# A change to a kernel

A Trainium2 kernel in Tile for eight cores. Each change is traced through the code before it is run; then its result is given, and at the end why.

## The inputs

From the reference program:

~~~python
D_MODEL = 1024
BATCH = 1
SEQ = 512
DEPTH = 2
GRID_W = 64
CTX_LEN = 256
EPS = 1e-6
CONV_DIM = 512
CONV_WIDTH = 31
MLSTM_HEADS = 4
MLSTM_QK = 64
MLSTM_V = 128
MLSTM_CHUNK = 64
AB_SIZES = (CONV_DIM, CONV_DIM, MLSTM_HEADS * MLSTM_QK, MLSTM_HEADS * MLSTM_QK,
            MLSTM_HEADS * MLSTM_V, MLSTM_HEADS * MLSTM_V, 4 * MLSTM_HEADS)
AB_IN = sum(AB_SIZES)
AB_OUT = CONV_DIM + MLSTM_HEADS * MLSTM_V
MLA_HEADS = 16
MLA_Q_LORA = 512
MLA_KV_LORA = 256
MLA_NOPE = 64
MLA_ROPE = 32
MLA_V = 64
MLA_QK = MLA_NOPE + MLA_ROPE
MLA_IN = MLA_Q_LORA + MLA_KV_LORA + MLA_ROPE
ROPE_BASE = 10000.0
ATTN_BLOCK = 128
FFN_DIM = 2816
FFN_CONV_WIDTH = 3
kernel_name = 'hybrid_conformer_mlstm_mla_prefix_dit'
~~~

The reference program's inputs, by name, type and shape, before any split over the cores:

~~~text
x: bfloat16 [1, 512, 1024]
c: bfloat16 [1, 1024]
ctx: bfloat16 [1, 256, 1024]
c_ctx: bfloat16 [1024]
ada_w: bfloat16 [2, 1024, 6144]
ada_b: bfloat16 [2, 6144]
ab_w_in: bfloat16 [1, 1024, 2576]
ab_gate_bias: bfloat16 [1, 16]
ab_conv_w: bfloat16 [1, 31, 512]
ab_conv_b: bfloat16 [1, 512]
ab_ln_g: bfloat16 [1, 512]
ab_ln_b: bfloat16 [1, 512]
ab_head_gain: bfloat16 [1, 512]
ab_w_out: bfloat16 [1, 1024, 1024]
mla_w_in: bfloat16 [1, 1024, 800]
mla_q_norm: bfloat16 [1, 512]
mla_kv_norm: bfloat16 [1, 256]
mla_w_uq: bfloat16 [1, 512, 1536]
mla_w_ukv: bfloat16 [1, 256, 2048]
mla_q_gain: bfloat16 [1, 96]
mla_k_gain: bfloat16 [1, 96]
mla_w_out: bfloat16 [1, 1024, 1024]
ffn_w_in: bfloat16 [2, 1024, 5632]
ffn_conv_w: bfloat16 [2, 3, 2816]
ffn_conv_b: bfloat16 [2, 2816]
ffn_w_out: bfloat16 [2, 2816, 1024]
~~~

## The kernel

This version passes the check below. Parts that the changes do not touch are left out, as marked.

~~~python
from contextlib import ExitStack
import numpy as np
import ml_dtypes
import concourse.bass as bass
from concourse import mybir
from concourse.kernels.custom_comms import mesh
BF = mybir.dt.bfloat16
F32 = mybir.dt.float32
F16 = mybir.dt.float16
ACT = mybir.ActivationFunctionType
ALU = mybir.AluOpType
AX = mybir.AxisListType
# ... lines 13 to 16 left out
def input_shard_spec():
    return {
# ... lines 19 to 21 left out
        "mla_w_uq": (None, None, MESH),
        "mla_w_ukv": (None, None, MESH),
# ... lines 24 to 26 left out
def _tables():
    t = {}
    p = np.arange(128)
    t["identf"] = np.eye(128, dtype=np.float32)
    t["identb"] = np.eye(128).astype(ml_dtypes.bfloat16)
    sgn = np.array([1, -1])
    tri = np.zeros((2, 128, 128), np.float32)
    inb = np.zeros((2, 128, 128), np.float32)
    big = np.zeros((2, 128, 4, 512), np.float32)
    for d in range(2):
        s = sgn[d]
        tri[d] = ((p[None, :] - p[:, None]) * s >= 0)
        inb[d] = np.where((p[:, None] - p[None, :]) * s >= 0, 0.0, NEG)
        for q in range(4):
            big[d, :, q, :] = np.where((np.arange(512)[None, :] - (128 * q + p[:, None])) * s >= 0, 0.0, NEG)
    order = [[0, 1, 2, 3, 4, 5], [1, 0, 5, 4, 3, 2]]
    p01 = np.zeros((2, 6, 6), np.float32)
# ... lines 44 to 46 left out
            for b2 in range(6):
                p01[d, b, b2] = 1.0 if pos[b2] < pos[b] else 0.0
    pneg = np.where(p01 > 0, 0.0, NEG).astype(np.float32)
    dt = np.concatenate([
        tri, inb,
        np.broadcast_to(p01.reshape(2, 1, 36), (2, 128, 36)),
        np.broadcast_to(pneg.reshape(2, 1, 36), (2, 128, 36)),
    ], axis=2).astype(np.float32)
    t["dirtab"] = dt
    t["bigmask"] = big.reshape(2, 128, 2048).astype(ml_dtypes.bfloat16)
    half = 16
    inv = (10000.0 ** (-np.arange(0, half, 2, dtype=np.float32) / half)).astype(np.float32)
    n = np.arange(512)
    row, col = (n // 64).astype(np.float32), (n % 64).astype(np.float32)
    ang = np.concatenate([row[:, None] * inv, col[:, None] * inv], axis=-1)
# ... lines 62 to 68 stand in the diff
        rk[r, :, 0, 32:] = C[:, 64 * r:64 * r + 64]
        rk[r, :, 1, 32:] = S[:, 64 * r:64 * r + 64]
    t["ropek"] = rk
    R = np.zeros((96, 96), np.float32)
    for i in range(16):
# ... lines 74 to 82 stand in the diff
    nc = tc.nc
    tab = {k: nc.inline_tensor(v, name="tab" + k) for k, v in _tables().items()}
    pid = nc.sync.partition_id()
    head = pid // 2
    dirn = pid % 2
    def nosync(later, earlier, why):
        tc.add_manual_dep(later.ins, earlier.ins.name, mybir.DependencyInfo(
            mybir.DependencyClass.NoSync, mybir.DependencyReason.DATA), reason=why)
    with tc.sbuf_pool(name="w", bufs=1) as wp, tc.sbuf_pool(name="wk", bufs=1) as wk, \
            tc.sbuf_pool(name="rot", bufs=2) as rot, ExitStack() as scope, tc.psum_pool(name="ps", bufs=4) as pp:
        def ps2(name="pp"):
            return pp.tile([128, 2, 512], F32, name=name, tag="pp")
        ld = nc.sync.dma_start
        lda = nc.scalar.dma_start
# ... lines 97 to 100 left out
        def collective(out, in_, stream=None, **kind):
            reducing = "reduce" in kind
            with tc.collective(replica_groups=GROUPS, shared_outs=[out], shared_ins=[in_] if reducing else [], sems=1, stream=stream) as cc:
                (recv,) = cc.sems
                inc = cc.remote_dma_broadcast_einops(out, in_, remote_sem=recv, **kind)
                trig = cc.last_trigger
                cc.wait_inc(recv, inc, acquire=[out], acquire_for_writing=[in_] if reducing else [])
            return trig
        chain = {"on": False, "last": None}
        def _strict(fn):
            def run(*a, **k):
                i = fn(*a, **k)
                if chain["on"]:
                    if chain["last"] is not None:
                        nosync(i, chain["last"], "tensor engine order")
                    chain["last"] = i
# ... lines 117 to 120 left out
        ld(out=xo[32:96, :], in_=ins["x"][0][bass.ds(pid * 64, 64), :])
        ld(out=xo[0:32, :], in_=ins["ctx"][0][bass.ds(pid * 32, 32), :])
        crow = wp.tile([16, 128], BF, name="crow")
        lda(out=crow[0:8, :], in_=ins["c"][0].rearrange("(k p) -> k p", p=128))
        lda(out=crow[8:16, :], in_=ins["c_ctx"][:].rearrange("(k p) -> k p", p=128))
        identb = wp.tile([128, 128], BF, name="identb")
        lda(out=identb[:], in_=tab["identb"][:, :])
        identh = wp.tile([128, 128], F16, name="identh")
        nc.vector.tensor_copy(identh[:], identb[:])
        ada01 = wp.tile([128, 8, 2, 128], BF, name="ada01")
        for ch in range(2):
            ld(out=ada01[:, :, ch, :], in_=ins["ada_w"][0].rearrange("(k p) n -> p k n", p=128)[:, :, bass.ds(pid * 128 + 1024 * ch, 128)])
        adab01 = wp.tile([1, 2, 128], BF, name="adab01")
        ld(out=adab01[:], in_=ins["ada_b"][0:1, :].rearrange("o (c n) -> o c n", n=1024)[:, 0:2, bass.ds(pid * 128, 128)])
        xc = s1.tile([96, 8, 128], BF, name="xc")
        ld(out=xc[32:96], in_=ins["x"][0].rearrange("(r t) n -> t r n", t=64)[:, :, bass.ds(pid * 128, 128)])
        ld(out=xc[0:32], in_=ins["ctx"][0].rearrange("(r t) n -> t r n", t=32)[:, :, bass.ds(pid * 128, 128)])
        wab = wp.tile([128, 8, 450], BF, name="wab")
        abw = ins["ab_w_in"][0].rearrange("(k p) n -> p k n", p=128)
        for dst, src, n in ((448, dirn * 8 + head + 2560, 1), (449, dirn * 8 + head + 2564, 1), (320, head * 128 + 1536, 128),
                            (192, head * 64 + 1024, 64), (256, head * 64 + 1280, 64)):
            ld(out=wab[:, :, dst:dst + n], in_=abw[:, :, bass.ds(src, n)])
        gbias = wp.tile([128, 2], BF, name="gbias")
        for i in range(2):
            ld(out=gbias[:, i:i + 1], in_=ins["ab_gate_bias"][0:1, bass.ds(dirn * 8 + head + 4 * i, 1)].to_broadcast([128, 1]))
        dirt = wp.tile([128, 328], F32, name="dirt")
        ld(out=dirt[:], in_=tab["dirtab"][bass.ds(dirn, 1), :, :].rearrange("o p n -> (o p) n"))
        identf = wp.tile([128, 128], F32, name="identf")
        ld(out=identf[:], in_=tab["identf"][:, :])
# ... lines 150 to 153 left out
        W = {}
        def load_ffn(L):
            wi = wp.tile([128, 8, 2, 352], BF, name=f"fwi{L}", tag="fwi")
            wo = wp.tile([128, 3, 1024], BF, name=f"fwo{L}", tag="t8" if L else "fwo0")
            fwi.append(wi)
            fwo.append(wo)
            ds = []
            for g in range(2):
                ds.append(ld(out=wi[:, :, g, :], in_=ins["ffn_w_in"][L].rearrange("(k p) n -> p k n", p=128)[:, :, bass.ds(pid * 352 + 2816 * g, 352)]))
            ds.append(ld(out=wo[:, 0:2, :], in_=ins["ffn_w_out"][L][0:256, :].rearrange("(k p) n -> p k n", p=128)))
            ds.append(ld(out=wo[0:96, 2, :], in_=ins["ffn_w_out"][L][256:352, :]))
            return ds
        def load_g1(after):
            ds = []
            for dst, src in ((0, pid * 64 + 512), (64, pid * 64 + 2048), (128, pid * 64)):
                ds.append(ld(out=wab[:, :, dst:dst + 64], in_=abw[:, :, bass.ds(src, 64)]))
            big = wp.tile([128, 4, 512], BF, name="big")
            ds.append(ld(out=big[:].rearrange("p a b -> p (a b)"), in_=tab["bigmask"][bass.ds(dirn, 1), :, :].rearrange("o p n -> (o p) n")))
            ada0 = wp.tile([128, 8, 512], BF, name="ada0", tag="t8")
            ds.append(ld(out=ada0[:], in_=ins["ada_w"][0].rearrange("(k p) n -> p k n", p=128)[:, :, bass.ds(pid * 512 + 2048, 512)]))
            ada1 = wp.tile([128, 8, 768], BF, name="ada1", tag="t12")
            ds.append(ld(out=ada1[:], in_=ins["ada_w"][1].rearrange("(k p) n -> p k n", p=128)[:, :, bass.ds(pid * 768, 768)]))
            adab = wp.tile([1, 1280], BF, name="adab")
            ds.append(ld(out=adab[:, 0:512], in_=ins["ada_b"][0:1, bass.ds(pid * 512 + 2048, 512)]))
            ds.append(ld(out=adab[:, 512:1280], in_=ins["ada_b"][1:2, bass.ds(pid * 768, 768)]))
            abwo = wp.tile([128, 8, 1024], BF, name="abwo", tag="wo")
            ds.append(ld(out=abwo[:], in_=ins["ab_w_out"][0].rearrange("(k p) n -> p k n", p=128)))
            ds += load_ffn(0)
            for d in ds:
                gate(d, after)
            W.update(big=big, ada0=ada0, ada1=ada1, adab=adab, abwo=abwo)
        def load_g2(after):
            ds = []
            mwi = wp.tile([128, 8, 800], BF, name="mwi", tag="t12")
            ds.append(ld(out=mwi[:], in_=ins["mla_w_in"][0].rearrange("(k p) n -> p k n", p=128)))
            wuq = wp.tile([128, 4, 192], BF, name="wuq")
            ds.append(ld(out=wuq[:], in_=ins["mla_w_uq"][0].rearrange("(k p) n -> p k n", p=128)))
# ... lines 191 to 202 stand in the diff
            W.update(mwi=mwi, wuq=wuq, wukv=wukv, ropeq=ropeq, ropek=ropek, rT=rT, rT2=rT2)
        def load_g3(after):
            ds = []
            mwo = wp.tile([128, 8, 1024], BF, name="mwo", tag="wo")
            ds.append(ld(out=mwo[:], in_=ins["mla_w_out"][0].rearrange("(k p) n -> p k n", p=128)))
            for d in ds:
                gate(d, after)
            W.update(mwo=mwo)
        def load_g4(after):
            for d in load_ffn(1):
# ... lines 213 to 220 stand in the diff
        nc.vector.memset(epst[:], EPS)
        lnsc = wp.tile([128, 1], F32, name="lnsc")
        nc.vector.memset(lnsc[:], float(-0.5 * np.log(96.0)))
        nc.scalar.preload_act_table_set("natural_log_exp_and_others")
        act = nc.scalar.activation
        V = nc.vector
        def rstd(out, ssum, n, rows=128, bias=0.0):
            act(out, ssum, ACT.Ln, scale=1.0 / n, bias=epst[0:rows, :])
# ... lines 229 to 238 stand in the diff
        rstd(rso_[:], rso_[:], 1024, rows=96)
        rsa = s1.tile([96, 8], F32, name="rsa")
        collective(rsa[:].rearrange("p (r o) -> p r o", o=1), rso_[:], repeat="R p f -> S p R f", stream="mods")
        cs = s1.tile([16, 128], F32, name="cs")
        act(cs[:], crow[:], ACT.Exp, scale=-1.0)
        V.tensor_scalar(cs[:], cs[:], 1.0, None, op0=ALU.add)
        V.reciprocal(cs[:], cs[:])
        csb = s1.tile([16, 128], F16, name="csb")
        V.tensor_tensor(csb[:], cs[:], crow[:], op=ALU.mult)
        pt = pp.tile([128, 1024], F16, name="ptc", tag="pp")
        transpose(pt[:, 0:16], csb[:], identh[0:16, 0:16])
        scT = wp.tile([128, 2, 8], F16, name="scT")
        V.tensor_copy(scT[:].rearrange("p a b -> p (a b)"), pt[:, 0:16])
        pm = ps2()
        for ch in range(2):
            for k in range(8):
                matmul(pm[:, 0, 2 * ch:2 * ch + 2], lhsT=ada01[:, k, ch, :], rhs=scT[:, :, k], start=k == 0, stop=False)
            matmul(pm[:, 0, 2 * ch:2 * ch + 2], lhsT=adab01[:, ch, :], rhs=onesb[0:1, 0:2], start=False, stop=True)
        mod0 = wp.tile([128, 2, 2], F32, name="mod0")
        V.tensor_copy(mod0[:, 0, :], pm[:, 0, 0:2])
        V.tensor_scalar(mod0[:, 1, :], pm[:, 0, 2:4], 1.0, None, op0=ALU.add)
        xn = s1.tile([96, 8, 128], F16, name="xn")
        for r in range(8):
            if r % 2 == 0:
                act(xn[:, r, :], xc[:, r, :], ACT.Copy, scale=rsa[:, r:r + 1])
            else:
                V.tensor_scalar(xn[:, r, :], xc[:, r, :], rsa[:, r:r + 1], None, op0=ALU.mult)
        vrow = s1.tile([64, 128], BF, name="vrow")
        nc.vector.memset(vrow[:], 0.0)
        ld(out=vrow[0:4, :], in_=ins["ab_ln_g"][0].rearrange("(k p) -> k p", p=128))
        ld(out=vrow[4:8, :], in_=ins["ab_ln_b"][0].rearrange("(k p) -> k p", p=128))
# ... lines 270 to 280 stand in the diff
        for L in range(2):
            o = VB + 12 * L
            lda(out=vrow[o:o + 6, :], in_=ins["ffn_conv_w"][L][:, 0:256].rearrange("i (m n) -> i m n", n=128))
            lda(out=vrow[o + 6:o + 9, 0:96], in_=ins["ffn_conv_w"][L][:, 256:352])
            lda(out=vrow[o + 9:o + 11, :], in_=ins["ffn_conv_b"][L][0:256].rearrange("(m n) -> m n", n=128))
            lda(out=vrow[o + 11:o + 12, 0:96], in_=ins["ffn_conv_b"][L:L + 1, 256:352])
        ptx = pp.tile([128, 8, 96], F16, name="ptx", tag="pp")
        for r in range(8):
            transpose(ptx[:, r, :], xn[:, r, :], identh[0:96, 0:96])
        h0 = s1.tile([128, 768], F16, name="h0")
        V.tensor_scalar(h0[:, 0:256].rearrange("p (r t) -> p r t", t=32), ptx[:, :, 0:32], mod0[:, 1, 1:2], mod0[:, 0, 1:2], op0=ALU.mult, op1=ALU.add)
        last_h = V.tensor_scalar(h0[:, 256:768].rearrange("p (r t) -> p r t", t=64), ptx[:, :, 32:96], mod0[:, 1, 0:1], mod0[:, 0, 0:1], op0=ALU.mult, op1=ALU.add)
        hT0 = wk.tile([128, 8, 768], F16, name="hT0", tag="A0")
        trig0 = collective(hT0[:], h0[:], repeat="R p f -> S p R f")
        load_g1(trig0)
        big, adab, ada0, ada1, abwo = (W[k] for k in ("big", "adab", "ada0", "ada1", "abwo"))
# ... lines 297 to 299 left out
        chain["on"] = True
# ... lines 301 to 306 left out
        def proj(c0, n):
            p = ps2()
# ... lines 309 to 311 left out
        warm(10)
# ... lines 313 to 317 left out
        for half in range(2):
            p = ps2()
# ... lines 320 to 325 left out
            V.tensor_tensor(gt[:, 3 * half:3 * half + 3, :], v3[:, :, 128:130], gb[:].unsqueeze(1).to_broadcast([128, 3, 2]), op=ALU.add)
            nc.scalar.copy(vt1[:, 3 * half:3 * half + 3, 0:128], v3[:, :, 0:128])
# ... lines 328 to 339 left out
        for pz in range(2):
            nc.gpsimd.tensor_tensor(cw[:, :, pz, :], dm[:].unsqueeze(1).to_broadcast([128, 16, 64]),
                                    wT[:, :, pz].unsqueeze(2).to_broadcast([128, 16, 64]), op=ALU.mult)
# ... lines 343 to 345 left out
        xT = wp.tile([128, 8, 96], F32, name="xT")
# ... lines 347 to 350 left out
        act(tmp6[:], tmp6[:], ACT.Exp, scale=-1.0)
        act(tmp6[:], tmp6[:], ACT.Ln, bias=1.0)
# ... lines 353 to 355 left out
        V.tensor_tensor(x36[:], lf[:].unsqueeze(1).to_broadcast([128, 6, 6]), p01.rearrange("p (a b) -> p a b", a=6), op=ALU.mult)
        V.tensor_reduce(X6[:], x36[:], axis=AX.X, op=ALU.add)
        qT = s1.tile([64, 768], F16, name="qT")
        kT = s1.tile([64, 768], F16, name="kT")
        pqk = ps2()
        proj_lat(pqk, 192, 128)
        nc.scalar.copy(qT[:, 256:768], pqk[0:64, 0, :])
        nc.scalar.mul(kT[:, 256:768], pqk[64:128, 0, :], 0.125)
        pB = ps2()
# ... lines 365 to 370 left out
        def bcast_rows(col):
            p = ps2()
# ... lines 373 to 378 left out
        nc.scalar.copy(qT[:, 0:256], pqk[0:64, 1, 0:256])
# ... lines 380 to 383 left out
        for b in range(6):
            src = pa[:, 0, 128 * (b - 2):128 * (b - 1)] if b >= 2 else pa[:, 1, 128 * b:128 * b + 128]
# ... lines 386 to 408 left out
        vt = wp.tile([128, 64], F32, name="vt")
# ... lines 410 to 457 left out
        for pz in range(2):
            rr = slice(64 * pz, 64 * pz + 64)
# ... lines 460 to 497 left out
        collective(modr[:].rearrange("p r a b -> p r (a b)"), modm[:].rearrange("p a b -> p (a b)"), repeat="R p f -> S p R f", stream="mods")
        mods = wp.tile([128, 2, 48, 2], F32, name="mods")
        V.tensor_copy(mods[:, 0, 16:48, :].rearrange("p (r m) s -> p r m s", m=4), modr[:, :, 0:4, :])
        V.tensor_copy(mods[:, 1, :, :].rearrange("p (r m) s -> p r m s", m=6), modr[:, :, 4:10, :])
        for L, c in ((0, 4), (1, 1), (1, 4)):
            V.tensor_scalar(mods[:, L, 8 * c:8 * c + 8, :], mods[:, L, 8 * c:8 * c + 8, :], 1.0, None, op0=ALU.add)
        uT = s1.tile([128, 4, 96], F16, name="uT")
        so = s1.tile([128, 4, 96], F16, name="so")
# ... lines 506 to 510 left out
        act(usq[:], uT[:], ACT.Square)
        hs = s1.tile([128, 4, 96], F32, name="hs", tag="kT")
        V.tensor_tensor(hs[:], Q[:, 0:8:2, 0, :], Q[:, 1:8:2, 0, :], op=ALU.add)
        hsq = s1.tile([128, 4, 96], BF, name="hsq")
        act(hsq[:], hs[:], ACT.Square)
        pl = ps2()
        for m in range(4):
            matmul(pl[:, 0, 0:96], lhsT=onesb[:], rhs=uT[:, m, :], start=m == 0, stop=m == 3)
        for m in range(4):
            matmul(pl[:, 1, 0:96], lhsT=onesb[:], rhs=usq[:, m, :], start=m == 0, stop=m == 3)
        ph = ps2()
        matmul(ph[:, 0, 0:384], lhsT=onesb[:], rhs=hsq[:].rearrange("p a b -> p (a b)"), start=True, stop=True)
        warm(8)
        mu = s1.tile([128, 96], F32, name="mu")
        var = s1.tile([128, 96], F32, name="var")
        V.tensor_scalar(mu[:], pl[:, 0, 0:96], 1.0 / 512, None, op0=ALU.mult)
        V.tensor_tensor(var[:], mu[:], mu[:], op=ALU.mult)
        V.scalar_tensor_tensor(var[:], pl[:, 1, 0:96], 1.0 / 512, var[:], op0=ALU.mult, op1=ALU.subtract)
# ... lines 529 to 532 left out
        rstd(hr[:].rearrange("p a b -> p (a b)"), ph[:, 0, 0:384], 128)
        silu_set = nc.scalar.preload_act_table_set("silu_and_others")
        nosync(silu_set, rstd(var[:], var[:], 1), "table order")
        mix = s1.tile([128, 8, 96], F16, name="mix", tag="xn")
        V.tensor_tensor(un[:], un[:], var[:].unsqueeze(1).to_broadcast([128, 4, 96]), op=ALU.mult)
        for m in range(4):
            last_si = act(mix[:, m, :], un[:, m, :], ACT.Silu, scale=vt[:, m:m + 1], bias=vt[:, 4 + m:5 + m])
# ... lines 540 to 542 left out
        V.tensor_tensor(hs[:], hs[:], hr[:], op=ALU.mult)
        for m in range(4):
            V.scalar_tensor_tensor(mix[:, 4 + m, :], hs[:, m, :], vt[:, 8 + m:9 + m], so[:, m, :], op0=ALU.mult, op1=ALU.mult)
        def out_proj(w, rhs_list, WT):
            p = (ps2(), ps2())
            for f in range(8):
                o = p[f // 4][:, f // 4, (f % 4) * WT:(f % 4) * WT + WT]
# ... lines 550 to 552 left out
        def segs(WT):
            return ((1, 0, 32), (0, 32, 64)) if WT == 96 else ((0, 0, 64),)
        def resid_psum(xin, p, L, c, WT):
            t = wk.tile([128, 8, 96], F32, name="rtmp", tag="rtmp")
            for bank in range(2):
                y = p[bank][:, bank, 0:4 * WT].rearrange("p (f t) -> p f t", t=WT)
                fs = slice(4 * bank, 4 * bank + 4)
                for s, o, w in segs(WT):
                    V.tensor_tensor(t[:, fs, o:o + w], y[:, :, o:o + w], mod(L, c, s, w, 4 * bank, 4), op=ALU.mult)
                V.tensor_tensor(xin[:, fs], xin[:, fs], t[:, fs, 0:WT], op=ALU.add)
        def resid_sb(xin, r, L, c, WT, f0, nf):
            t = wk.tile([128, 2, 96], F32, name="rtq", tag="rtq")
            for s, o, w in segs(WT):
                V.tensor_tensor(t[:, 0:nf, o:o + w], r[:, :, o:o + w], mod(L, c, s, w, f0, nf), op=ALU.mult)
            V.tensor_tensor(xin, xin, t[:, 0:nf, 0:WT], op=ALU.add)
        def modnorm(xin, L, c, WT, out, step=4):
            sq = wk.tile([128, 8, 96], BF, name="sq", tag="sq")
            t = wk.tile([128, 8, 96], F32, name="rtmp", tag="rtmp")
            p = ps2()
            for f0 in range(0, 8, step):
                fs = slice(f0, f0 + step)
                act(sq[:, fs, 0:WT], xin[:, fs], ACT.Square)
                for s, o, w in segs(WT):
                    V.tensor_tensor(t[:, fs, o:o + w], xin[:, fs, o:o + w], mod(L, c + 1, s, w, f0, step), op=ALU.mult)
                for f in range(f0, f0 + step):
                    matmul(p[:, 0, 0:WT], lhsT=onesb[:], rhs=sq[:, f, 0:WT], start=f == 0, stop=f == 7)
            rr = wk.tile([128, 96], F32, name="rr", tag="rr")
            rstd(rr[:, 0:WT], p[:, 0, 0:WT], 1024)
            for f0, nf, eng in ((0, 1, nc.gpsimd), (1, 3, V), (4, 2, nc.gpsimd), (6, 2, V)):
                fs = slice(f0, f0 + nf)
                eng.tensor_tensor(t[:, fs, 0:WT], t[:, fs, 0:WT], rr[:, 0:WT].unsqueeze(1).to_broadcast([128, nf, WT]), op=ALU.mult)
                for s, o, w in segs(WT):
                    eng.tensor_tensor(out[:, fs, o:o + w], t[:, fs, o:o + w], mod(L, c, s, w, f0, nf), op=ALU.add)
        y = out_proj(abwo, [mix[:, k, :] for k in range(8)], 96)
        chain["on"] = False
        resid_psum(xT[:], y, 0, 2, 96)
        def ffn(L, xin, WT):
            hm = wk.tile([128, 8, 96], F16, name=f"hm{L}")
            modnorm(xin, L, 3, WT, hm)
            hT = []
            for hf in range(2):
                h = wk.tile([128, 8, 4, WT], F16, name=f"hT{L + 1}{hf}", tag=f"A{hf}")
                hh = hm[:, 4 * hf:4 * hf + 4, 0:WT]
                trigF = collective(h[:].rearrange("p r f t -> p r (f t)"), hh.rearrange("p f t -> p (f t)") if WT == 96 else hh,
                                   repeat="R p f -> S p R f" if WT == 96 else "R p f t -> S p R (f t)", stream=f"ag{hf}")
                hT.append(h)
# ... lines 599 to 605 stand in the diff
            msz = (128, 128, 96)
            last = None
            for mt in range(3):
                n = msz[mt]
                cg = [vt[0:n, o0 + (2 * i + mt if mt < 2 else 6 + i):o0 + (2 * i + mt if mt < 2 else 6 + i) + 1] for i in range(3)]
                cb = vt[0:n, o0 + 9 + mt:o0 + 10 + mt]
                pg, pv = ps2(), ps2()
                for hf in range(2):
                    for bank, ntok, w, o in sg_:
                        for g, p in ((0, pg), (1, pv)):
                            for k in range(4 * hf, 4 * hf + 4):
                                matmul(p[0:n, bank, 0:ntok], lhsT=fwi[L][:, k, g, 128 * mt:128 * mt + n], rhs=hT[hf][:, :, k % 4, o:o + w], start=k == 0, stop=k == 7)
                for bank, ntok, w, o in sg_:
                    t = rot.tile([128, 512], F32, name="cv")
                    g = pg[0:n, bank, 0:ntok]
                    act(t[0:n, 0:ntok], g, ACT.Identity, scale=cg[1], bias=cb)
                    V.scalar_tensor_tensor(t[0:n, 1:ntok], g[:, 0:ntok - 1], cg[0], t[0:n, 1:ntok], op0=ALU.mult, op1=ALU.add)
                    V.scalar_tensor_tensor(t[0:n, 0:ntok - 1], g[:, 1:ntok], cg[2], t[0:n, 0:ntok - 1], op0=ALU.mult, op1=ALU.add)
# ... lines 624 to 626 left out
                    V.tensor_tensor(actT[0:n, mt, a0:a0 + ntok], pv[0:n, bank, 0:ntok], ge[0:n, 0:ntok], op=ALU.mult)
# ... lines 628 to 630 left out
            for hf in range(4):
                RSI = wk.tile([128, 8, 2, WT], F16, name=f"rsi{L}{hf}", tag=f"B{hf}")
                RSO = wk.tile([128, 2, WT], F16, name=f"rso{L}{hf}")
                for f2 in range(2):
                    f = 2 * hf + f2
                    p = ps2()
                    for bank, ntok, w, o in sg_:
                        a0 = 0 if bank == 0 else 512
                        for mt in range(3):
                            n = msz[mt]
                            matmul(p[:, bank, 0:ntok], lhsT=fwo[L][0:n, mt, 128 * f:128 * f + 128], rhs=actT[0:n, mt, a0:a0 + ntok], start=mt == 0, stop=mt == 2)
                        src = p[:, bank, 0:ntok].rearrange("p (r t) -> p r t", t=w)
                        if bank == 0 and f % 2 == 0:
                            nc.scalar.copy(RSI[:, :, f2, o:o + w], src)
                        else:
                            V.tensor_copy(RSI[:, :, f2, o:o + w], src)
                collective(RSO[:], RSI[:], reduce="R p S f t -> S p f t", op=ALU.add, stream=f"rs{hf % 2}")
                rso.append(RSO)
            for hf in range(4):
# ... lines 650 to 779 stand in the diff
        xl = wp.tile([128, 8, 64], F32, name="xl")
        V.tensor_copy(xl[:], xT[:, :, 32:96])
        resid_psum(xl[:], y, 1, 2, 64)
        ffn(1, xl[:], 64)
        xb = s2.tile([128, 8, 64], BF, name="xb")
        V.tensor_copy(xb[:], xl[:])
        pf = pp.tile([128, 8, 128], BF, name="pf", tag="pp")
        for f in range(8):
            transpose(pf[0:64, f, :], xb[:, f, :], identb[:])
        fo = s2.tile([128, 512], BF, name="fo")
        for hf in range(2):
            V.tensor_copy(fo[64 * hf:64 * hf + 64, :].rearrange("p (f n) -> p f n", f=4), pf[0:64, 4 * hf:4 * hf + 4, :])
        FA = wk.tile([128, 8, 512], BF, name="FA", tag="C")
        mesh.tile_mesh_allgather_device(tc, FA[:], fo[:], "R p f -> S p R f", replica_groups=GROUPS)
        ov = outs[0][0].rearrange("(r t) n -> t r n", t=64)
        for hf in range(2):
            nc.sync.dma_start(out=ov[:, :, 512 * hf:512 * hf + 512], in_=FA[64 * hf:64 * hf + 64, :, :])
~~~

## The check

Each version is built for the chip and then run in the instruction-level simulator with its race detector on. The run must end, and the outputs must be finite and agree with the reference within bounds. A version can fail by a data race, a semaphore race, a deadlock, NaN or inf, wrong values, a read of memory that it has not written, or a refusal by the build. The simulator fills memory that was never written with NaN and refuses most reads of bytes that still belong to an earlier tile. Tile gives a tile its slot at its first write; tiles of one tag take their slots in the order in which the code first writes them, while other ready work may be reordered; a deadlock over slots is found when the kernel is built.

## Change 1, to the kernel above

~~~diff
--- before.py
+++ after.py
@@ -62,7 +62,10 @@
     c, s = np.cos(ang), np.sin(ang)
     C = np.repeat(c.T, 2, axis=0).astype(np.float32)
     S = np.repeat(s.T, 2, axis=0).astype(np.float32)
-    t["ropeq"] = np.stack([C, S], axis=1).astype(np.float16)
+    rq = np.zeros((96, 2, 512), np.float32)
+    for h in range(2):
+        rq[64 * h:64 * h + 32] = np.stack([C, S], axis=1)
+    t["ropeq"] = rq.astype(np.float16)
     rk = np.zeros((8, 32, 2, 96), np.float32)
     rk[:, :, 0, 0:32] = 1.0
     for r in range(8):
@@ -74,9 +77,9 @@
         R[64 + 2 * i, 64 + 2 * i + 1] = -1.0
         R[64 + 2 * i + 1, 64 + 2 * i] = 1.0
     t["rT"] = R.T.copy().astype(ml_dtypes.bfloat16)
-    R2 = np.zeros((64, 64), np.float32)
+    R2 = np.zeros((96, 96), np.float32)
     for h in range(2):
-        R2[32 * h:32 * h + 32, 32 * h:32 * h + 32] = R[64:96, 64:96]
+        R2[64 * h:64 * h + 32, 64 * h:64 * h + 32] = R[64:96, 64:96]
     t["rT2"] = R2.T.copy().astype(ml_dtypes.bfloat16)
     return t
 def kernel(tc, ins, outs):
@@ -191,12 +194,12 @@
             wukv = wp.tile([128, 2, 256], BF, name="wukv")
             ds.append(ld(out=wukv[:], in_=ins["mla_w_ukv"][0].rearrange("(k p) n -> p k n", p=128)))
             ropeq = wp.tile([96, 2, 512], F16, name="ropeq")
-            ds.append(ld(out=ropeq[64:96, :, :], in_=tab["ropeq"][:, :, :]))
+            ds.append(ld(out=ropeq[:], in_=tab["ropeq"][:, :, :]))
             ropek = wp.tile([96, 2, 96], F32, name="ropek")
             ds.append(ld(out=ropek[64:96, :, :], in_=tab["ropek"][bass.ds(pid, 1), :, :, :].rearrange("o p a b -> (o p) a b")))
             rT = wp.tile([96, 96], BF, name="rT")
             ds.append(ld(out=rT[:], in_=tab["rT"][:, :]))
-            rT2 = wp.tile([64, 64], BF, name="rT2")
+            rT2 = wp.tile([96, 96], BF, name="rT2")
             ds.append(ld(out=rT2[:], in_=tab["rT2"][:, :]))
             for d in ds:
                 gate(d, after)
@@ -213,8 +216,12 @@
                 gate(d, after)
         onesb = wp.tile([128, 128], BF, name="onesb")
         nc.vector.memset(onesb[:], 1.0)
-        ones16 = wp.tile([32, 96], BF, name="ones16")
+        ones16 = wp.tile([64, 128], BF, name="ones16")
         nc.vector.memset(ones16[:], 16.0)
+        half1 = wp.tile([128, 128], BF, name="half1")
+        nc.vector.memset(half1[:], 0.0)
+        for h in range(2):
+            nc.vector.memset(half1[64 * h:64 * h + 64, 64 * h:64 * h + 64], 1.0)
         onesf = wp.tile([128, 128], F32, name="onesf")
         nc.vector.memset(onesf[:], 1.0)
         epst = wp.tile([128, 1], F32, name="epst")
@@ -229,10 +236,10 @@
             return act(out, out, ACT.Exp, scale=-0.5, bias=bias)
         warmb = wp.tile([128, 512], BF, name="warmb")
         nc.gpsimd.memset(warmb[:], 0.0)
-        def warm(n, rhs=None):
+        def warm(n, rhs=None, w=512):
             p = ps2("warm")
             for i in range(n):
-                matmul(p[:, i % 2, :], lhsT=onesb[:], rhs=warmb[:] if rhs is None else rhs, start=True, stop=True)
+                matmul(p[:, i % 2, 0:w], lhsT=onesb[:], rhs=warmb[:] if rhs is None else rhs, start=True, stop=True)
         junk = s1.tile([96, 1024], BF, name="junk")
         rso_ = s1.tile([96, 1], F32, name="rs_own")
         act(junk[:], xo[:], ACT.Square, accum_out=rso_[:])
@@ -270,11 +277,10 @@
         ld(out=vrow[8:12, :], in_=ins["ab_head_gain"][0].rearrange("(k p) -> k p", p=128))
         ld(out=vrow[12:16, :], in_=ins["mla_q_norm"][0].rearrange("(k p) -> k p", p=128))
         ld(out=vrow[16:18, :], in_=ins["mla_kv_norm"][0].rearrange("(k p) -> k p", p=128))
-        ld(out=vrow[18:19, 0:96], in_=ins["mla_q_gain"][:, :])
         ld(out=vrow[19:20, 0:96], in_=ins["mla_k_gain"][:, :])
         for s in range(2):
             ld(out=vrow[20:21, 64 * s:64 * s + 64], in_=ins["ab_conv_b"][:, :])
-            ld(out=vrow[45:46, 32 * s:32 * s + 32], in_=ins["mla_q_gain"][:, 64:96])
+            ld(out=vrow[45:46, 64 * s:64 * s + 32], in_=ins["mla_q_gain"][:, 64:96])
             ld(out=vrow[46:47, 64 * s:64 * s + 64], in_=ins["mla_q_gain"][:, 0:64])
             ld(out=vrow[47:48, 64 * s:64 * s + 64], in_=ins["mla_k_gain"][:, 0:64])
         VB = 21
@@ -599,7 +605,7 @@
             if L == 0:
                 load_g2(trigF)
                 load_g3(trigF)
-            warm(16, hm[:].rearrange("p f t -> p (f t)")[:, 0:512] if WT == 96 else hm[:, :, 0:64])
+            warm(8, hm[:].rearrange("p f t -> p (f t)")[:, 0:512] if WT == 96 else hm[:, :, 0:64])
             sg_ = [(0, 512, 64, WT - 64)] + ([(1, 256, 32, 0)] if WT == 96 else [])
             o0 = VB + 12 * L
             actT = wk.tile([128, 3, 768], F16, name="actT", tag="actT")
@@ -650,130 +656,178 @@
                 resid_sb(xin[:, 2 * hf:2 * hf + 2, :], rso[hf], L, 5, WT, 2 * hf, 2)
         ffn(0, xT[:], 96)
         mwi, wuq, wukv, ropeq, ropek, rT = (W[k] for k in ("mwi", "wuq", "wukv", "ropeq", "ropek", "rT"))
+        rT2 = W["rT2"]
         scope.close()
         s2 = scope.enter_context(tc.sbuf_pool(name="s2", bufs=1, reuse_waits="tile"))
         rot2 = scope.enter_context(tc.sbuf_pool(name="rot2", bufs=2, reuse_waits="tile"))
         h1 = s2.tile([128, 8, 96], F16, name="h1")
         modnorm(xT[:], 1, 0, 96, h1)
-        M6 = s2.tile([128, 544], F16, name="M6")
-        nc.gpsimd.memset(M6[:], 0.0)
-        pq = ps2()
-        for m in range(4):
-            for k in range(8):
-                matmul(pq[:, 0, 64 * m:64 * m + 64], lhsT=mwi[:, k, 128 * m:128 * m + 128], rhs=h1[:, k, 32:96], start=k == 0, stop=k == 7)
-        pk = ps2()
+        M6k = s2.tile([128, 288], F16, name="M6k")
+        nc.gpsimd.memset(M6k[:], 0.0)
+        M6q = s2.tile([128, 256], F16, name="M6q")
+        wqr = s2.tile([128, 4, 96], BF, name="wqr")
+        nc.gpsimd.memset(wqr[:], 0.0)
+        for h in range(2):
+            nc.gpsimd.tensor_copy(wqr[:, :, 64 * h:64 * h + 32], wuq[:, :, 96 * h + 64:96 * h + 96])
+        chain["on"] = True
+        pk, pr = ps2(), ps2()
         for m in range(2):
             for k in range(8):
                 matmul(pk[:, 0, 96 * m:96 * m + 96], lhsT=mwi[:, k, 512 + 128 * m:640 + 128 * m], rhs=h1[:, k, :], start=k == 0, stop=k == 7)
         for k in range(8):
-            matmul(pk[0:96, 1, 0:96], lhsT=mwi[:, k, 704:800], rhs=h1[:, k, :], start=k == 0, stop=k == 7)
+            matmul(pr[0:96, 0, 0:96], lhsT=mwi[:, k, 704:800], rhs=h1[:, k, :], start=k == 0, stop=k == 7)
+        sqk = s2.tile([128, 192], BF, name="sqk")
+        act(sqk[:], pk[:, 0, 0:192], ACT.Square)
+        gk = s2.tile([96, 96], F16, name="gk")
+        act(gk[:], pr[0:96, 0, 0:96], ACT.Copy, scale=vt[0:96, 19:20])
+        act(M6k[32:64, 192:288], pr[64:96, 0, 0:96], ACT.Square, scale=0.25)
+        pq = ps2()
+        def queries_in(m):
+            for k in range(8):
+                matmul(pq[:, 0, 64 * m:64 * m + 64], lhsT=mwi[:, k, 128 * m:128 * m + 128], rhs=h1[:, k, 32:96], start=k == 0, stop=k == 7)
+        queries_in(0)
+        pn = ps2()
+        for m in range(2):
+            matmul(pn[:, 0, 0:96], lhsT=onesb[:], rhs=sqk[:, 96 * m:96 * m + 96], start=m == 0, stop=m == 1)
+        matmul(pn[0:96, 1, 0:96], lhsT=rT[:], rhs=gk[:], start=True, stop=True)
+        rk = s2.tile([128, 96], F32, name="rk")
+        rstd(rk[:], pn[:, 0, 0:96], 256)
+        for m in range(1, 4):
+            queries_in(m)
+        kt1 = s2.tile([96, 2, 96], F32, name="kt1")
+        V.tensor_tensor(kt1[64:96, 1, :], gk[64:96, :], ropek[64:96, 0, :], op=ALU.mult)
+        for m in range(2):
+            V.scalar_tensor_tensor(M6k[:, 96 * m:96 * m + 96], pk[:, 0, 96 * m:96 * m + 96], vt[:, 16 + m:17 + m], rk[:], op0=ALU.mult, op1=ALU.mult)
+        V.tensor_tensor(kt1[64:96, 0, :], pn[64:96, 1, 0:96], ropek[64:96, 1, :], op=ALU.mult)
+        V.tensor_tensor(M6k[64:96, 192:288], kt1[64:96, 0, :], kt1[64:96, 1, :], op=ALU.add)
+        V.tensor_tensor(M6k[0:32, 192:288], kt1[64:96, 0, :], kt1[64:96, 1, :], op=ALU.add)
+        MK = wk.tile([128, 8, 288], F16, name="MK", tag="C")
+        collective(MK[:], M6k[:], repeat="R p f -> S p R f", stream="ag0")
         sqq = s2.tile([128, 256], BF, name="sqq")
         act(sqq[:], pq[:, 0, 0:256], ACT.Square)
-        sqk = s2.tile([128, 192], BF, name="sqk")
-        act(sqk[:], pk[:, 0, 0:192], ACT.Square)
-        act(M6[0:32, 448:544], pk[64:96, 1, 0:96], ACT.Square, scale=0.25)
-        pn = ps2()
+        pn2 = ps2()
         for m in range(4):
-            matmul(pn[:, 0, 0:64], lhsT=onesb[:], rhs=sqq[:, 64 * m:64 * m + 64], start=m == 0, stop=m == 3)
-        for m in range(2):
-            matmul(pn[:, 1, 0:96], lhsT=onesb[:], rhs=sqk[:, 96 * m:96 * m + 96], start=m == 0, stop=m == 1)
+            matmul(pn2[:, 0, 0:64], lhsT=onesb[:], rhs=sqq[:, 64 * m:64 * m + 64], start=m == 0, stop=m == 3)
         rq = s2.tile([128, 64], F32, name="rq")
-        rk = s2.tile([128, 96], F32, name="rk")
-        rstd(rq[:], pn[:, 0, 0:64], 512)
-        rstd(rk[:], pn[:, 1, 0:96], 256)
+        rstd(rq[:], pn2[:, 0, 0:64], 512)
         for m in range(4):
-            V.scalar_tensor_tensor(M6[:, 64 * m:64 * m + 64], pq[:, 0, 64 * m:64 * m + 64], vt[:, 12 + m:13 + m], rq[:], op0=ALU.mult, op1=ALU.mult)
-        for m in range(2):
-            V.scalar_tensor_tensor(M6[:, 256 + 96 * m:352 + 96 * m], pk[:, 0, 96 * m:96 * m + 96], vt[:, 16 + m:17 + m], rk[:], op0=ALU.mult, op1=ALU.mult)
-        gk = s2.tile([96, 96], F16, name="gk")
-        act(gk[:], pk[0:96, 1, 0:96], ACT.Copy, scale=vt[0:96, 19:20])
-        matmul(pk[0:96, 1, 128:224], lhsT=rT[:], rhs=gk[:], start=True, stop=True)
-        kt1 = s2.tile([96, 2, 96], F32, name="kt1")
-        V.tensor_tensor(kt1[64:96, 0, :], pk[64:96, 1, 128:224], ropek[64:96, 1, :], op=ALU.mult)
-        V.scalar_tensor_tensor(kt1[64:96, 1, :], pk[64:96, 1, 0:96], vt[64:96, 19:20], ropek[64:96, 0, :], op0=ALU.mult, op1=ALU.mult)
-        V.tensor_tensor(M6[64:96, 448:544], kt1[64:96, 0, :], kt1[64:96, 1, :], op=ALU.add)
-        MA = wk.tile([128, 8, 544], F16, name="MA", tag="C")
-        trigM = collective(MA[:], M6[:], repeat="R p f -> S p R f")
+            V.scalar_tensor_tensor(M6q[:, 64 * m:64 * m + 64], pq[:, 0, 64 * m:64 * m + 64], vt[:, 12 + m:13 + m], rq[:], op0=ALU.mult, op1=ALU.mult)
+        MQ = wk.tile([128, 8, 256], F16, name="MQ", tag="CQ")
+        trigM = collective(MQ[:], M6q[:], repeat="R p f -> S p R f", stream="ag1")
         load_g4(trigM)
+        warm(20, M6k[:, 0:256], 256)
+        wkv = wukv[:].rearrange("p m (h n) -> p m h n", h=2)
+        pkn = ps2()
+        for hf in range(2):
+            for m in range(2):
+                matmul(pkn[:, hf, 0:384], lhsT=wkv[:, m, :, 0:64], rhs=MK[:, 4 * hf:4 * hf + 4, 96 * m:96 * m + 96], start=m == 0, stop=m == 1)
+        ks = s2.tile([128, 2, 384], BF, name="ks")
+        act(ks[:], pkn[:, :, 0:384], ACT.Square)
         ckc = s2.tile([128, 2, 8, 96], F16, name="ckc")
-        for m in range(2):
-            nc.gpsimd.tensor_copy(ckc[:, m], MA[:, :, 256 + 96 * m:352 + 96 * m])
+        V.tensor_copy(ckc[:, 0], MK[:, :, 0:96])
+        nc.gpsimd.tensor_copy(ckc[:, 1], MK[:, :, 96:192])
         vv = s2.tile([128, 2, 6, 128], F16, name="vv")
         nc.gpsimd.memset(vv[:], 1.0)
-        for b0 in range(0, 6, 3):
-            p = ps2()
-            for j in range(3):
-                b = b0 + j
-                for m in range(2):
-                    matmul(p[:, 0, 128 * j:128 * j + 128], lhsT=ckc[:, m].rearrange("p r t -> p (r t)")[:, 128 * b:128 * b + 128],
-                                     rhs=wukv[:, m, :].rearrange("p (h n) -> p h n", h=2)[:, :, 64:128], start=m == 0, stop=m == 1)
-            v4 = p[:, 0, 0:384].rearrange("p (j h n) -> p j h n", j=3, h=2)
-            nc.scalar.copy(vv[:, 0, b0:b0 + 3, 0:64], v4[:, :, 0, :])
-            nc.scalar.copy(vv[:, 1, b0:b0 + 3, 64:128], v4[:, :, 1, :])
-        at = s2.tile([128, 512], F16, name="at")
+        pv_ = ps2()
+        for b in range(6):
+            for m in range(2):
+                matmul(pv_[:, b // 3, 128 * (b % 3):128 * (b % 3) + 128], lhsT=ckc[:, m].rearrange("p r t -> p (r t)")[:, 128 * b:128 * b + 128],
+                       rhs=wkv[:, m, :, 64:128], start=m == 0, stop=m == 1)
+        psk = ps2()
+        for hf in range(2):
+            matmul(psk[:, hf, 0:384], lhsT=half1[:], rhs=ks[:, hf, :], start=True, stop=False)
+            matmul(psk[:, hf, 0:384], lhsT=ones16[32:64, :], rhs=MK[32:64, 4 * hf:4 * hf + 4, 192:288], start=False, stop=True)
+        rrk = s2.tile([128, 2, 384], F32, name="rrk")
+        rstd(rrk[:], psk[:, :, 0:384], 96)
+        pqn, pqr = ps2(), ps2()
+        wq2 = wuq[:].rearrange("p k (h n) -> p k h n", h=2)
+        for k in range(4):
+            matmul(pqn[:, 0, :], lhsT=wq2[:, k, :, 0:64], rhs=MQ[:, :, 64 * k:64 * k + 64], start=k == 0, stop=k == 3)
+        for k in range(4):
+            matmul(pqr[0:96, 0, :], lhsT=wqr[:, k, :], rhs=MQ[:, :, 64 * k:64 * k + 64], start=k == 0, stop=k == 3)
+        qsN = s2.tile([128, 512], BF, name="qsN")
+        qsR = s2.tile([96, 512], BF, name="qsR")
+        gq = s2.tile([96, 512], F16, name="gq")
+        act(qsN[:], pqn[:, 0, :], ACT.Square)
+        act(qsR[:], pqr[0:96, 0, :], ACT.Square)
+        act(gq[:], pqr[0:96, 0, :], ACT.Copy, scale=vt[0:96, 45:46])
+        psq = ps2()
+        matmul(psq[:, 0, :], lhsT=half1[:], rhs=qsN[:], start=True, stop=False)
+        matmul(psq[:, 0, :], lhsT=half1[0:96, :], rhs=qsR[:], start=False, stop=True)
+        matmul(psq[0:96, 1, :], lhsT=rT2[:], rhs=gq[:], start=True, stop=True)
+        rrq = s2.tile([128, 512], F32, name="rrq")
+        rstd(rrq[:], psq[:, 0, :], 96, bias=lnsc[:])
+        v5 = pv_[:, :, 0:384].rearrange("p a (b h n) -> p a b h n", b=3, h=2)
+        for a in range(2):
+            nc.scalar.copy(vv[:, 0, 3 * a:3 * a + 3, 0:64], v5[:, a, :, 0, :])
+            nc.scalar.copy(vv[:, 1, 3 * a:3 * a + 3, 64:128], v5[:, a, :, 1, :])
+        t1 = s2.tile([96, 512], F32, name="t1")
+        t2 = s2.tile([96, 512], F32, name="t2")
+        nc.gpsimd.tensor_tensor(t2[:], gq[:], ropeq[:, 0, :], op=ALU.mult)
+        qa = [s2.tile([97, 512], F16, name=f"qa{h}") for h in range(2)]
+        ka = [s2.tile([97, 768], F16, name=f"ka{h}") for h in range(2)]
         for h in range(2):
-            qa = s2.tile([97, 512], F16, name=f"qa{h}")
-            ka = s2.tile([97, 8, 96], F16, name=f"ka{h}")
-            nc.gpsimd.memset(ka[96:97], 64.0)
-            p = ps2()
-            for k in range(4):
-                matmul(p[0:96, 0, :], lhsT=wuq[:, k, 96 * h:96 * h + 96], rhs=MA[:, :, 64 * k:64 * k + 64], start=k == 0, stop=k == 3)
-            qs = rot2.tile([96, 512], BF, name="qs")
-            act(qs[:], p[0:96, 0, :], ACT.Square)
-            gq = rot2.tile([96, 512], F16, name="gq")
-            act(gq[:], p[0:96, 0, :], ACT.Copy, scale=vt[0:96, 18:19])
-            pr = ps2()
-            matmul(pr[0:96, 0, :], lhsT=onesb[0:96, 0:96], rhs=qs[:], start=True, stop=True)
-            matmul(pr[0:96, 1, :], lhsT=rT[:], rhs=gq[:], start=True, stop=True)
-            rr = rot2.tile([96, 512], F32, name="rrq")
-            rstd(rr[:], pr[0:96, 0, :], 96, rows=96, bias=lnsc[0:96, :])
-            V.scalar_tensor_tensor(qa[0:64, :], p[0:64, 0, :], vt[0:64, 18:19], rr[0:64, :], op0=ALU.mult, op1=ALU.mult)
-            t1 = rot2.tile([96, 512], F32, name="t1")
-            t2 = rot2.tile([96, 512], F32, name="t2")
-            V.tensor_tensor(t1[64:96], pr[64:96, 1, :], ropeq[64:96, 1, :], op=ALU.mult)
-            V.scalar_tensor_tensor(t2[64:96], p[64:96, 0, :], vt[64:96, 18:19], ropeq[64:96, 0, :], op0=ALU.mult, op1=ALU.mult)
-            V.tensor_tensor(t1[64:96], t1[64:96], t2[64:96], op=ALU.add)
-            V.tensor_tensor(qa[64:96, :], t1[64:96], rr[64:96], op=ALU.mult)
-            p = ps2()
-            ks = rot2.tile([64, 8, 96], BF, name="ks")
-            pr = ps2()
-            rr2 = rot2.tile([96, 8, 96], F32, name="rrk")
-            for hf in range(2):
-                for m in range(2):
-                    matmul(p[0:64, hf, 0:384], lhsT=wukv[:, m, 128 * h:128 * h + 64], rhs=ckc[:, m, 4 * hf:4 * hf + 4, :].rearrange("p r t -> p (r t)"), start=m == 0, stop=m == 1)
-                kk = ks[:, 4 * hf:4 * hf + 4, :].rearrange("p r t -> p (r t)")
-                act(kk, p[0:64, hf, 0:384], ACT.Square)
-                matmul(pr[0:96, hf, 0:384], lhsT=onesb[0:64, 0:96], rhs=kk, start=True, stop=False)
-                matmul(pr[0:96, hf, 0:384], lhsT=ones16[:], rhs=MA[0:32, 4 * hf:4 * hf + 4, 448:544], start=False, stop=True)
-                r3 = rr2[:, 4 * hf:4 * hf + 4, :].rearrange("p r t -> p (r t)")
-                rstd(r3, pr[0:96, hf, 0:384], 96, rows=96)
-                V.scalar_tensor_tensor(ka[0:64, 4 * hf:4 * hf + 4, :].rearrange("p r t -> p (r t)"), p[0:64, hf, 0:384], vt[0:64, 19:20], r3[0:64], op0=ALU.mult, op1=ALU.mult)
-            V.tensor_tensor(ka[64:96], MA[64:96, :, 448:544], rr2[64:96], op=ALU.mult)
-            kf = ka[:].rearrange("p r t -> p (r t)")
-            nm = s2.tile([128, 4], F32, name=f"nm{h}")
+            nc.gpsimd.memset(ka[h][96:97], 64.0)
+            hs_ = slice(64 * h, 64 * h + 64)
+            hr_ = slice(64 * h, 64 * h + 32)
+            V.scalar_tensor_tensor(ka[h][0:64, :].rearrange("p (a b) -> p a b", a=2), pkn[hs_, :, 0:384], vt[hs_, 47:48], rrk[hs_], op0=ALU.mult, op1=ALU.mult)
+            eng = V if h == 0 else nc.gpsimd
+            eng.tensor_tensor(ka[h][64:96, :].rearrange("p (r t) -> p r t", t=96), MK[hr_, :, 192:288], rrk[hr_].rearrange("p a (r t) -> p (a r) t", t=96), op=ALU.mult)
+        V.tensor_tensor(t1[:], psq[0:96, 1, :], ropeq[:, 1, :], op=ALU.mult)
+        V.tensor_tensor(t1[:], t1[:], t2[:], op=ALU.add)
+        for h in range(2):
+            hs_ = slice(64 * h, 64 * h + 64)
+            hr_ = slice(64 * h, 64 * h + 32)
+            V.tensor_tensor(qa[h][64:96, :], t1[hr_], rrq[hr_], op=ALU.mult)
+            V.scalar_tensor_tensor(qa[h][0:64, :], pqn[hs_, 0, :], vt[hs_, 46:47], rrq[hs_], op0=ALU.mult, op1=ALU.mult)
+        nm = s2.tile([128, 2, 4], F32, name="nm")
+        nmb = s2.tile([128, 2, 4], F16, name="nmb")
+        def maxima(h):
             for qt in range(4):
                 p = ps2()
                 for hf in range(2):
-                    matmul(p[:, hf, 0:384], lhsT=qa[0:96, 128 * qt:128 * qt + 128], rhs=kf[0:96, 384 * hf:384 * hf + 384], start=True, stop=True)
-                V.tensor_reduce(nm[:, qt:qt + 1], p[:, :, 0:384], axis=AX.XY, op=ALU.max, negate=True)
-            nmb = s2.tile([128, 4], F16, name=f"nmb{h}")
-            V.tensor_scalar(nmb[:], nm[:], 1.0 / 64, None, op0=ALU.mult)
+                    matmul(p[:, hf, 0:384], lhsT=qa[h][0:96, 128 * qt:128 * qt + 128], rhs=ka[h][0:96, 384 * hf:384 * hf + 384], start=True, stop=True)
+                V.tensor_reduce(nm[:, h, qt:qt + 1], p[:, :, 0:384], axis=AX.XY, op=ALU.max, negate=True)
+            V.tensor_scalar(nmb[:, h, :], nm[:, h, :], 1.0 / 64, None, op0=ALU.mult)
+        def max_row(h):
             p = ps2()
             for qt in range(4):
-                matmul(p[0:1, 0, 128 * qt:128 * qt + 128], lhsT=nmb[:, qt:qt + 1], rhs=identh[:], start=True, stop=True)
-            nc.scalar.copy(qa[96:97, :], p[0:1, 0, :])
-            po = ps2()
-            for kb in range(6):
+                matmul(p[0:1, 0, 128 * qt:128 * qt + 128], lhsT=nmb[:, h, qt:qt + 1], rhs=identh[:], start=True, stop=True)
+            nc.scalar.copy(qa[h][96:97, :], p[0:1, 0, :])
+        at = s2.tile([128, 512], F16, name="at")
+        po = [None, None]
+        def pv(h, pe, j):
+            for i in range(2):
+                kb = 2 * j + i
+                matmul(po[h][:, 0, :], lhsT=vv[:, h, kb, :], rhs=pe[:, i, :], start=kb == 0, stop=kb == 5)
+        def attend(h, between):
+            prev = None
+            for j in range(3):
                 p = ps2()
-                matmul(p[:, 0, :], lhsT=kf[:, 128 * kb:128 * kb + 128], rhs=qa[:, :], start=True, stop=True)
-                pe = rot2.tile([128, 512], F16, name="pe")
-                act(pe[:], p[:, 0, :], ACT.Exp)
-                matmul(po[:, 0, :], lhsT=vv[:, h, kb, :], rhs=pe[:], start=kb == 0, stop=kb == 5)
+                for i in range(2):
+                    matmul(p[:, i, :], lhsT=ka[h][:, 128 * (2 * j + i):128 * (2 * j + i) + 128], rhs=qa[h][:], start=True, stop=True)
+                pe = rot2.tile([128, 2, 512], F16, name="pe")
+                act(pe[:], p[:], ACT.Exp)
+                if j == 0:
+                    between()
+                    po[h] = ps2()
+                if prev is not None:
+                    pv(h, prev, j - 1)
+                prev = pe
+            pv(h, prev, 2)
+        def finish_head(h):
             dn, vr = (slice(64, 128), slice(0, 64)) if h == 0 else (slice(0, 64), slice(64, 128))
             rd = rot2.tile([128, 512], F32, name="rd")
-            act(rd[vr, :], po[dn, 0, :], ACT.Ln)
+            act(rd[vr, :], po[h][dn, 0, :], ACT.Ln)
             act(rd[vr, :], rd[vr, :], ACT.Exp, scale=-1.0)
-            V.tensor_tensor(at[vr, :], po[vr, 0, :], rd[vr, :], op=ALU.mult)
+            V.tensor_tensor(at[vr, :], po[h][vr, 0, :], rd[vr, :], op=ALU.mult)
+        maxima(0)
+        max_row(0)
+        attend(0, lambda: maxima(1))
+        max_row(1)
+        attend(1, lambda: finish_head(0))
+        finish_head(1)
+        chain["on"] = False
         ar8 = s2.tile([128, 8, 64], F16, name="ar8")
         mesh.tile_mesh_alltoall_device(tc, ar8[:], at[:].rearrange("p (s t) -> p s t", t=64), replica_groups=GROUPS)
         y = out_proj(W["mwo"], [ar8[:, k, :] for k in range(8)], 64)
~~~

### Trace

1. Hunks in order.
- `ropeq` table becomes [96,2,512], heads at rows 0 and 64, zeros between.
- `rT2` table and tile become [96,96]; the `ropeq` load fills all 96 rows.
- `ones16` becomes [64,128]; `half1` is new, block diagonal.
- `warm` gains a width; one call drops from 16 to 8.
- `vrow` row 18 is dropped; row 45 is laid out at columns 0 and 64.
- The MLA part is rewritten: `M6`/`MA` split into `M6k`/`MK` (tag C, stream ag0) and `M6q`/`MQ` (tag CQ, stream ag1). Both heads share tiles, attention is pipelined, and the PE chain is on.

2. Tables. `C` and `S` are [32,512], and `np.stack([C, S], axis=1)` is [32,2,512], which fits `rq[64 * h:64 * h + 32]` for h=0 and 1. The load is [96,2,512] into [96,2,512], both F16. `R2` blocks sit at 0 and 64; `W["rT2"]` is filled by `W.update(... rT2=rT2)`. Row 45 gets columns 0:32 and 64:96; 32:64 stay zero from `nc.vector.memset(vrow[:], 0.0)`. The copy from `vrow` to `vt` is left out; rows 45 to 47 were loaded before the change, and `vt` has 64 columns.

3. Does any read of `M6k` meet unwritten bytes? `nc.gpsimd.memset(M6k[:], 0.0)` covers it. Columns 0:192 take the latents. Columns 192:288 take rope at rows 0:32 and 64:96 and squares at 32:64; rows 96:128 stay zero. The squares are written by `act(M6k[32:64, 192:288], pr[64:96, 0, 0:96], ... scale=0.25)`, so x²/16, and `ones16` of 16.0 restores x². Closed.

4. Legality of the key block. `M6k[0:32] = kt1[64:96] + kt1[64:96]`: both SBUF inputs start in one quadrant, so the Trainium skill's hang rule for two SBUF inputs in different quadrants does not apply; only the output moves. `kt1[64:96, 1]` reads `gk[64:96]` and `ropek[64:96]`, the same start. `gk` rows 0:64 hold scaled latents, but R is nonzero only inside 64:96.

5. The K=32 matmul: `lhsT=ones16[32:64, :], rhs=MK[32:64, ...]`, both from partition 32, following `half1[:]` with K=128 into the same bank. Could these be two row tiles writing one bank at once? The K=128 matmul occupies all four row groups, including group 1, so they are not disjoint tiles. The same holds for `half1[0:96, :]` after `half1[:]`. `start=True` comes first and `stop=True` second, with M=128 both times. Closed.

6. Head sums. `pkn` rows 0:64 are head 0 and 64:128 head 1, since `wkv[:, m, :, 0:64]` has free size 2×64. `half1` sums each half separately, and `ones16` adds the rope squares to all 128 rows. For queries, `wqr` is zeroed and then filled at 0:32 from wuq columns 64:96, and at 64:96 from 160:192. So `pqr` rows 32:64 are 0, `qsR` there is 0, and `half1[0:96]` sends rows 0:32 to head 0 and 64:96 to head 1. `gq`, `psq[32:64,1]`, `t1` and `t2` are finite zeros in the gap.

7. Normalised operands. For h=1, `ka[1][0:64]` takes `pkn[64:128]`, `vt[64:128,47]` and `rrk[64:128]`: one PSUM tensor, one SBUF tensor, starts equal. `ka[1][64:96]` runs on GpSimd from `MK[64:96]` and `rrk[64:96]`, with no PSUM. The view `"p a (r t) -> p (a r) t"` merges strides 384 and 96, with 4×96=384, giving [32,8,96]. `qa[h][64:96]` uses `t1[hr_]` and `rrq[hr_]`; `qa[h][0:64]` uses `pqn[hs_]`. Row 96 of `qa` comes from `max_row`, and of `ka` from the memset 64.0. All 97 rows are written before `attend`.

8. PSUM slots: four of two banks, which is all eight. First writes run pk, pr, pq, pn, pn2, warm, pkn, pv_, psk, pqn, pqr, psq.
- pn2 is the fifth: pr is released by `gk` and the square, which need no later PE work.
- pqr: live are pkn, pv_, psk, pqn. psk frees after the Ln of `rstd(rrk)`, which needs only earlier matmuls.
- psq: live are pkn, pv_, pqn, pqr. The pv_ copies are written after `rstd(rrq)`, which reads psq; is that a cycle? pqr has three readers, `qsR`, `gq` and nothing else — a count of two on rechecking — and both precede psq. The slot of pqr frees, so there is no cycle.
- maxima(0), first trip: pkn frees after the two `ka` operations, which need `rrk` and not a new PE tile.

9. Attention, first trip: p, Exp into pe slot 0, then `between()` runs `maxima(1)` with four short tiles, each freed by its reduce. `po[0]` is first written in `pv(0, prev, 0)` at j=1, after the p of j=1. At j=2, Exp needs pe slot 0, released by that `pv`, issued before j=2's score matmuls. Last: `pv(h, prev, 2)`. Head 1, j=0 needs the slot of head 0's j=1, read by `pv(0, prev, 1)`, issued earlier. `finish_head(0)` releases `po[0]` before `po[1]` is created. In the order of the code at most three tiles are live. `kb` runs 0..5 with start at 0 and stop at 5. Each score group is 512 fp32, one bank.

10. Values. `pv_` puts block b at bank b//3, columns 128(b%3); `v5` with b=3, h=2, n=64 matches. Groups sharing a bank run to completion one after another, so a later `first_mm` clears only finished groups' bits. The key order (r,t) agrees between `ckc`, `pkn` and `ka`.

11. Collectives. MK takes tag C with 4608 bytes, below FA's 8192; CQ adds 4096. Dropping the rot2 tiles takes 31744 bytes down to 8192, against about 15 KiB of new s2 tiles, so space shrinks. Streams ag0 and ag1 are already used once per ffn, each call with its own `sems=1`. What `stream` selects is not printed. Each collective has its own destination tile, acquired by `acquire=[out]`, and both sources are written only before sending. `load_g4(trigM)` still precedes `ffn(1)`.

12. Remaining operands. `warm(20, M6k[:, 0:256], 256)` writes 256 columns from 256 columns of written data. `act(pe[:], p[:], ACT.Exp)` is 1024 elements over two banks, inside the 4K PSUM limit. The stationary operand with two free dimensions, `wq2[:, k, :, 0:64]`, steps along the partition only; the Trainium skill's dim-0 rule allows that. Its acceptance by the builder is not visible here.

13. Weighing: no certain fault was met. The riskiest new access is psq taking a slot while pkn, pv_ and pqn are held, closed by `act(gq[:], pqr[0:96, 0, :], ACT.Copy, ...)`, which ends pqr before psq is written. The residual doubts are the two-dimensional stationary operand and the unseen stream rules. The forecast is that the version passes.

Verdict before the run: it passes the check (chance of passing: 80 in 100).

### Result

The version was refused by the build.

~~~text
AssertionError: matmul: the stationary operand (lhsT) lowers to [[512, 128], [128, 2], [1, 64]], which must be a [K, M] pattern with exactly one free dimension (got 3 dims including the partition dim); slice or rearrange lhsT so its free dims merge (the compiler back end: "RHS AP can only have one free dimension")
~~~

## Trying a fix

The message says that `lhsT` keeps two free dimensions: [128, 2] and [1, 64] on a row of 512. Those numbers are `wkv[:, m, :, 0:64]`: `wukv` holds 2×256 elements a row, its heads lie 128 apart, and only 64 of each 128 columns are taken, so the dimensions cannot merge. Change 1 set this off in the `pkn` matmul by serving both heads at once. `wq2[:, k, :, 0:64]` in the `pqn` matmul has the same slip, [96, 2] and [1, 64], which step 12 allowed. A repair has to supply each stationary operand as one run of 128 columns. Packing both into new tiles beside `wqr` keeps both heads in one matmul. The value matmul's `wkv[:, m, :, 64:128]` is a moving operand and may stay.

~~~diff
--- before.py
+++ after.py
@@ -667,7 +667,11 @@
         M6q = s2.tile([128, 256], F16, name="M6q")
         wqr = s2.tile([128, 4, 96], BF, name="wqr")
+        wqn = s2.tile([128, 4, 128], BF, name="wqn")
+        wkn = s2.tile([128, 2, 128], BF, name="wkn")
         nc.gpsimd.memset(wqr[:], 0.0)
         for h in range(2):
             nc.gpsimd.tensor_copy(wqr[:, :, 64 * h:64 * h + 32], wuq[:, :, 96 * h + 64:96 * h + 96])
+            nc.gpsimd.tensor_copy(wkn[:, :, 64 * h:64 * h + 64], wukv[:, :, 128 * h:128 * h + 64])
+            nc.gpsimd.tensor_copy(wqn[:, :, 64 * h:64 * h + 64], wuq[:, :, 96 * h:96 * h + 64])
         chain["on"] = True
         pk, pr = ps2(), ps2()
@@ -721,5 +725,5 @@
         for hf in range(2):
             for m in range(2):
-                matmul(pkn[:, hf, 0:384], lhsT=wkv[:, m, :, 0:64], rhs=MK[:, 4 * hf:4 * hf + 4, 96 * m:96 * m + 96], start=m == 0, stop=m == 1)
+                matmul(pkn[:, hf, 0:384], lhsT=wkn[:, m, :], rhs=MK[:, 4 * hf:4 * hf + 4, 96 * m:96 * m + 96], start=m == 0, stop=m == 1)
         ks = s2.tile([128, 2, 384], BF, name="ks")
         act(ks[:], pkn[:, :, 0:384], ACT.Square)
@@ -741,7 +745,6 @@
         rstd(rrk[:], psk[:, :, 0:384], 96)
         pqn, pqr = ps2(), ps2()
-        wq2 = wuq[:].rearrange("p k (h n) -> p k h n", h=2)
         for k in range(4):
-            matmul(pqn[:, 0, :], lhsT=wq2[:, k, :, 0:64], rhs=MQ[:, :, 64 * k:64 * k + 64], start=k == 0, stop=k == 3)
+            matmul(pqn[:, 0, :], lhsT=wqn[:, k, :], rhs=MQ[:, :, 64 * k:64 * k + 64], start=k == 0, stop=k == 3)
         for k in range(4):
             matmul(pqr[0:96, 0, :], lhsT=wqr[:, k, :], rhs=MQ[:, :, 64 * k:64 * k + 64], start=k == 0, stop=k == 3)
~~~

`wkn[:, m, :]` and `wqn[:, k, :]` are each 128 adjacent columns, head 0 in 0:64 and head 1 in 64:128, so the product rows stay where `pkn` and `pqn` readers expect them. Both tiles are fully written by two copies each. They add 512 and 1024 bytes a partition, against the larger amount freed in `rot2`. The build stopped early, so a slot deadlock, a race or a stream fault may still be hidden; that is the main risk. Chance of passing: 77 in 100.

The patched version passed the check.

The run confirms that packed stationary operands satisfy the build and that the rest of change 1 passes the check with them; the patched version was not run on a chip. The patch cures the fault and keeps both heads in one matmul. The try asked for one run of 128 columns, which is more than the message demands: a matmul for each head, with its 64 adjacent columns as `lhsT` as before the change, also has one free dimension. It gives up 1536 bytes a partition and four GpSimd copies. Loading the packed columns directly in `load_g2` would be another place to mend. No run tested the `wkn` and `wqn` hunks apart.

## Why change 1 failed

The rule comes from the message itself: `lhsT` must be a [K, M] pattern with exactly one free dimension. Two free dimensions, each of more than one element, merge only when the outer step equals the inner count times the inner step.

Before the change each head was sliced alone, as in `lhsT=wukv[:, m, 128 * h:128 * h + 64]`, which is one run. The two-dimensional head slice stood only in `rhs`.

On a chip. The build refuses this version, so no program exists and nothing reaches a chip.

The trace in hindsight. Step 12 went wrong. It reached the operand form in `wq2[:, k, :, 0:64]` and passed it because later dimensions step along the partition. That dim-0 rule concerns which partitions an operand reaches, not how many free dimensions a stationary operand may have. The step then called the builder's acceptance not visible. Step 13 kept the operand as a residual doubt, named the slot of `psq` as the riskiest access instead, and still forecast a pass.

Step 6 read `wkv[:, m, :, 0:64]` as "free size 2×64" for the head layout and did not ask whether that shape is legal as `lhsT`.

The printed code offered a contrast. The visible stationary operands of the old version have one free dimension, or are rearranged to have one, as `ckc[:, m].rearrange("p r t -> p (r t)")` is before slicing. Multi-dimension patterns appear as `rhs`.

The refusal alone said nothing for or against the PSUM and space steps. The patched version then passed with that tile order unchanged and two more tiles in `s2`, so neither a slot deadlock nor a lack of space was hidden behind it.

To carry over. When heads are merged into one matmul by a strided weight view, check that the free dimensions of `lhsT` merge into one (outer step equal to inner count times inner step); a pattern used as `rhs` is no evidence that it is allowed as `lhsT`.
